# A change to a kernel

A Trainium2 kernel in raw Bass. Each change is traced through the code before it is run; then its result is given, and at the end why.

## The inputs

From the reference program:

~~~python
D_MODEL = 1024
BATCH = 1
SEQ = 512
DEPTH = 1
EPS = 1e-6
CONV_WIDTH = D_MODEL
CONV_K = 3
GDN_HEADS = 8
GDN_DK = 128
GDN_DV = 128
GDN_CONV_K = 4
GDN_CHUNK = 64
GDN_QK = GDN_HEADS * GDN_DK
GDN_VW = GDN_HEADS * GDN_DV
D_FF = 256 * ((8 * D_MODEL // 3 + 255) // 256)
FFN_CONV_K = 3
IN_SPLITS = (CONV_WIDTH, CONV_WIDTH, CONV_WIDTH, GDN_QK, GDN_QK, GDN_VW, GDN_VW, GDN_HEADS, GDN_HEADS, D_MODEL, D_MODEL)
IN_WIDTH = sum(IN_SPLITS)
CHUNK = 64
HEAD_DIM = 64
POOL_WINDOWS = (2, 4, 8, 16)
POOL_WIDTH = D_MODEL // 4
POOL_GROUP = POOL_WIDTH // len(POOL_WINDOWS)
DSA_WIDTH = 3 * D_MODEL // 8
DSA_HEADS = DSA_WIDTH // HEAD_DIM
FOX_WIDTH = 3 * D_MODEL // 8
FOX_HEADS = FOX_WIDTH // HEAD_DIM
MIX_WIDTH = POOL_WIDTH + DSA_WIDTH + FOX_WIDTH
IDX_HEADS = 8
IDX_DIM = 32
DSA_TOPK_MAX = 256
DSA_QBLOCK = 32
FOX_QBLOCK = 128
RMS_EPS = 1e-6
IN_COLS = 2 * POOL_WIDTH + 4 * DSA_WIDTH + IDX_HEADS * IDX_DIM + IDX_DIM + IDX_HEADS + 4 * FOX_WIDTH + FOX_HEADS
def setup_inputs(seed=0):
    out = dict(first_inputs(seed))
    for name, value in second_inputs(seed + 1).items():
        if name != "x":
            out[name + "_2"] = value
    return out
def setup_inputs(seed=0):
    import zlib
    import numpy as np
    out = dict(_drawn_inputs(seed))
    spreads = {}
    factors = {'gdn_norm_g': 7.622, 'norm_ffn_g': 3.721, 'norm_g_2': 5.373, 'final_g_2': 2.808}
    for name, (base, spread) in spreads.items():
        noise = np.random.default_rng([zlib.crc32(name.encode()), seed]).standard_normal(out[name].shape)
        drawn = base * np.exp(spread * noise) if base else spread * noise
        out[name] = __import__('jax').numpy.asarray(drawn.astype(out[name].dtype))
    for name, factor in factors.items():
        out[name] = (out[name] * factor).astype(out[name].dtype)
    return out
~~~

## The kernel

This version passes the check below. Parts that the changes do not touch are left out, as marked.

~~~python
from contextlib import ExitStack
import concourse.bass as bass
from concourse import mybir
P = 128
F32 = mybir.dt.float32
F32R = mybir.dt.float32r
ALU = mybir.AluOpType
ACT = mybir.ActivationFunctionType
AX_X = mybir.AxisListType.X
ds = bass.ds
T = 512
TC = T // P
D = 1024
KD = D // P
HEADS = 8
FF = 2816
FB = FF // P
EPS = 1e-6
NEG = -1.0e30
A_BG, A_CG, A_XV, A_Q, A_K, A_V, A_Z = (i * D for i in range(7))
A_AB = 7 * D
A_GA = A_AB + 2 * HEADS
A_GB = A_GA + D
H_HI, H_LO = 0, KD
YA_HI, YA_LO = 2 * KD, 3 * KD
YB_HI, YB_LO = 4 * KD, 5 * KD
MIX_HI, MIX_LO = 2 * KD, 3 * KD
FF_CUT = (12, 10)
FF_HI, FF_LO = 2 * KD, 4 * KD
SLOTS_A = 4 * KD
C_G, C_NEGE, C_E, C_BETA, C_BKD, C_EL = (TC * i for i in range(6))
N_COL = 6 * TC
N_TAP = 3 * 4 + 3
R_MIX_G = 0
R_CONV_A = 8
R_CONV_G = 32
R_FFN_G = 128
R_CONV_F = 136
R_FIN_G = R_CONV_F + 3 * 2 * FB
R_G2 = R_FIN_G + 8
R_PSC = R_G2 + 8
R_GDN_G = R_PSC + 2
R_END = R_GDN_G + 1
PAR_DMAS = 13
HX = 6
GROUPS = HX
IDX_HEADS = 8
TOPK = 128
FILL, TAKEN = -3.0e38, -3.3e38
B_PV, B_PG, B_DQ, B_DK, B_DV, B_DG, B_IQ = 0, 256, 512, 896, 1280, 1664, 2048
B_IK, B_IW, B_FQ, B_FK, B_FV, B_FG, B_FF = 2304, 2336, 2344, 2728, 3112, 3496, 3880
B_END = B_FF + HX
SEL_AT = [P * c * (c + 1) // 2 for c in range(TC + 1)]
Z_UNITS = ([("thin", 0, 0), ("iq", 0, B_IQ), ("iq", 1, B_IQ + P)]
# ... lines 55 to 57 left out
W_ORDER = (5, 6, 7, 2, 3, 4, 0, 1)
MASKED = -3.0e38
def readers():
    n = {"act": 0, "dve": 0}
    out = []
    for what, _, _ in Z_UNITS:
        who = "dve" if what == "k" else "act"
        n[who] += 1
        out.append((who, n[who]))
    return out
Z_READER = readers()
def reads_of(what):
    return [count for (name, _, _), (_, count) in zip(Z_UNITS, Z_READER) if name == what]
Q_READ, V_READ, G_READ, PV_READ, PG_READ = (reads_of(w) for w in ("q", "v", "g", "pv", "pg"))
def schedule():
    at = {}
    put = lambda u, m, e: at.setdefault((u, m), []).append(e)
    put(1, 1, ("turn_iw",))
    put(2, 1, ("cum_f",))
    put(3, 1, ("turn_f",))
    todo = [(c, h) for c in range(1, TC) for h in range(IDX_HEADS)]
    for n, (c, h) in enumerate(todo):
        put((14 + n // 2) // 4, (14 + n // 2) % 4, ("score", n, c, h))
    rounds = [(r, c) for c in range(1, TC) for r in range(TOPK // 8)]
    for n, (r, c) in enumerate(rounds):
        put((20 + n) // 4, (20 + n) % 4, ("round", r, c))
    todo = {}
    for t in range(2 * GROUPS):
        start = 4 * 6 + 1 + 8 * t
        for c in range(TC):
            todo.setdefault(start + 2 * c + 2, []).append((5, ("weigh", c, t)))
            todo.setdefault(start + 2 * c + 4, []).append((0, ("t", c, t)))
            todo.setdefault(start + 2 * c, []).append((3, ("s", c, t)))
        todo.setdefault(start + 11, []).append((1, ("pv", 0, t)))
        if t % 2 == 0:
            todo.setdefault(start + 2, []).append((2, ("turn_v", t // 2)))
    last = len(Z_UNITS)
    todo.setdefault(4 * last - 4, []).append((4, ("pool", 0)))
    todo.setdefault(4 * last, []).append((4, ("pool", 1)))
    for slot in sorted(todo):
        for _, e in sorted(todo[slot], key=lambda x: x[0]):
            put(slot // 4, slot % 4, e)
    assert max(todo) == 4 * last
    return at
class Steps:
    def __init__(self, eng, sem):
        self.eng, self.sem, self.base, self.n = eng, sem, 0, 0
    def link(self, ins):
        ins.then_inc(self.sem, 1)
        self.n += 1
        self.eng.wait_ge(self.sem, self.base + self.n)
    def enter(self, i, per):
        self.at, self.base, self.n, self.per = self.base + self.n, self.base + self.n + i * per, 0, per
    def leave(self, turns):
        assert self.n == self.per, (self.n, self.per)
        self.base, self.n = self.at + turns * self.per, 0
def hybrid_block_kernel(nc, x, norm_mix_g, w_in, conv_a_w, gdn_conv_w, gdn_A_log, gdn_dt_bias, gdn_norm_g,
                        w_a_out, w_b_out, w_o, norm_ffn_g, w_up, ffn_conv_w, w_down, norm_final_g,
                        w_in_2, norm_g_2, pool_w_2, pool_scale_2, fox_bf_2, w_out_2, final_g_2, out):
    with ExitStack() as ctx:
        def sb(name, shape, dt=F32):
            return ctx.enter_context(nc.sbuf_tensor(name, shape, dt))
        def sem(name):
            return ctx.enter_context(nc.semaphore(name))
        raw = sb("raw", [P, 4, KD * P])
        whi = sb("whi", [P, 2, KD * P], F32R)
        wlo = sb("wlo", [P, 2, KD * P], F32R)
# ... lines 125 to 133 left out
        Kt = sb("Kt", [P, TC, P])
        Vt = sb("Vt", [P, TC, P])
        KT = sb("KT", [P, TC, P])
        QT = sb("QT", [P, TC, P])
        dec = sb("dec", [P, TC, P])
        LT = sb("LT", [P, TC, P])
        AT = sb("AT", [P, TC, P])
# ... lines 141 to 143 left out
        S = sb("S", [P, P])
# ... lines 145 to 147 left out
        ident = sb("ident", [P, P])
        ones = sb("ones", [P, P])
# ... lines 150 to 161 left out
        ss = sb("ss", [P, 4, TC])
        rr = sb("rr", [P, 8, TC])
        mhalf = sb("mhalf", [P, 2 * TC])
# ... lines 165 to 169 left out
        guard = nc.sbuf_tensor("act_b", [P, 2 * KD, T], F32R)
# ... lines 171 to 181 left out
        def slot(n):
            return act_a[:, n, :] if n < SLOTS_A else act_b[:, n - SLOTS_A, :]
        def flat(t):
            return t[:].rearrange("p c j -> p (c j)")
        def ring(g, what):
            return gate[:, 4 * (g % 2) + what, :]
# ... lines 188 to 197 left out
        gb = ctx.enter_context(nc.psum_tensor("gb", [P, 4, T], F32))
        gd = ctx.enter_context(nc.psum_tensor("gd", [P, 4, T], F32))
        xin = gate[:].rearrange("p (c a) t -> p c (a t)", c=TC)
        prow = Kt[:].rearrange("p c j -> p (c j)")
        def wide(ap):
            return ap.unsqueeze(2).to_broadcast([P, TC, P])
        def over(ap):
            return ap.unsqueeze(1).to_broadcast([P, TC, P])
        def halved(ap, l, right=0):
            w = 2 << l
            v = ap.rearrange("p (b j) -> p b j", j=2 * w)
            return v[:, :, right * w:right * w + w]
        def bank(t):
            return t.rearrange("p (c j) -> p c j", c=TC)
        raw_landed = [sem(f"raw_landed{i}") for i in range(4)]
        hi_ready = sem("hi_ready")
        split_ready = sem("split_ready")
# ... lines 215 to 222 left out
        masks_ready = sem("masks_ready")
# ... lines 224 to 229 left out
        xss_ready = sem("xss_ready")
        xr_ready = sem("xr_ready")
# ... lines 232 to 306 left out
        up_lo = sem("up_lo")
# ... lines 308 to 328 left out
        s_done = sem("s_done")
# ... lines 330 to 345 left out
        def blocks(w):
            return w[0].rearrange("(k p) n -> p k n", p=P)
        w_in_v, w_a_v, w_b_v, w_o_v = blocks(w_in), blocks(w_a_out), blocks(w_b_out), blocks(w_o)
        w_up_v, w_dn_v = blocks(w_up), blocks(w_down)
        N_AB = 0
        N_B = 1
        N_C1 = N_B + 8 * HEADS
        N_C2 = N_C1 + KD
        N_D = N_C2 + 2 * KD
        N_UP = [N_D + KD, 0]
        N_DN = [N_UP[0] + 2 * FF_CUT[0], 0]
        N_UP[1] = N_DN[0] + 2 * KD
        N_DN[1] = N_UP[1] + 2 * FF_CUT[1]
        N_Z = N_DN[1] + 2 * KD
        N_W = N_Z + len(Z_UNITS)
        plan = schedule()
        R_C2 = KD
        R_D = R_C2 + KD
        R_UP = [R_D + KD, R_D + KD + FF_CUT[0] + KD]
        R_DN = [R_UP[0] + FF_CUT[0], R_UP[1] + FF_CUT[1]]
        B_COLS = (A_Q, A_K, A_V, A_CG, A_XV, A_BG, A_GA, A_Z)
        block = ctx.enter_context(nc.Block())
        @block.sync
        def _(sp):
            def load(n, i, src, k=KD):
                if not isinstance(n, int) or n >= 4:
                    sp.wait_ge(split_ready, n - 3)
                dst = raw[:, i % 4, 0:k * P].rearrange("p (k n) -> p k n", k=k)
                sp.dma_start(dst, src).then_inc(raw_landed[i % 4], 16)
# ... lines 375 to 396 left out
            def column(less):
                return ds(sp.snap(past) + less, P)
            def head_loads(h):
                for s in range(8):
                    load(N_B + 8 * h + s, N_B + s, w_in_v[:, :, column(B_COLS[s] - 3 * P)])
                sp.reg_add(past, past, P)
# ... lines 403 to 431 left out
            for u, (what, g, c) in enumerate(Z_UNITS):
                n = N_Z + u
                if what == "thin":
                    sp.wait_ge(split_ready, n - 3)
                    dst = raw[:, n % 4, :].rearrange("p (k n) -> p k n", k=KD)
                    sp.dma_start(dst[:, :, 64:P], w2[:, :, B_END - 64:B_END]).then_inc(iw_extra, 16)
# ... lines 438 to 448 left out
            for i, k in enumerate(W_ORDER):
                n = N_W + i
                sp.wait_ge(split_ready, n - 3)
                sp.dma_start(raw[:, n % 4, :], w_out_2[0, k * P:k * P + P, :]).then_inc(raw_landed[n % 4], 16)
            for c in range(TC):
                sp.wait_ge(outs_ready, c + 1)
# ... lines 455 to 458 left out
        def _(pe):
            def unit(n, i, b, k0, rhs_hi, rhs_lo, kn=KD, first=True, last=True, parts=1, ready=None):
                pe.wait_ge(split_ready, n + 1)
                todo = []
                for k in range(kn):
# ... lines 464 to 468 left out
                for m, (l, r) in enumerate(todo):
                    if ready and m % 3 == 0:
                        pe.wait_ge(ready[0], ready[1] + m // 3 + 1)
                    ins = pe.matmul(gb[:, b, :], l, r, start=(first and m == 0), stop=(last and m == len(todo) - 1))
                    if m == len(todo) - 1:
# ... lines 474 to 476 left out
            def whole(*a, **k):
                for _ in unit(*a, **k):
                    pass
            def norm_sum(n, ring, start, stop, bank=0):
                pe.wait_ge(xsq_ready, n + 1)
                pe.matmul(gd[:, bank, :], ones[:], (cx, ca)[ring][:], start=start, stop=stop).then_inc(xsq_used, 1)
            def norm_spread(norm, banks=(1,)):
                pe.wait_ge(xr_ready, norm + 1)
                for i, b in enumerate(banks):
                    for c in range(TC):
                        ins = pe.matmul(gd[:, b, c * P:c * P + P], rr[:, 4 + i, c:c + 1].to_broadcast([P, P]), ident[:],
                                        start=True, stop=True)
                ins.then_inc(xrb_ready, 1)
            pe.wait_ge(masks_ready, 1)
            pe.wait_ge(x_landed, 16 * TC)
            for k in range(KD):
                if k >= 2:
                    pe.wait_ge(xT_ready, k - 1)
                for c in range(TC):
                    ins = pe.transpose(gd[:, 2 + k % 2, c * P:c * P + P], xin[:, c, k * P:k * P + P], ident[:])
                ins.then_inc(x_turned, 1)
                if k:
                    norm_sum(k - 1, (k - 1) % 2, k == 1, False)
            pe.wait_ge(par_landed, 16 * PAR_DMAS)
            for r in range((R_END + P - 1) // P):
                m = min(P, R_END - r * P)
                ins = pe.transpose(gd[:, 1, r * P:r * P + m], prow[0:m, r * P:r * P + P], ident[0:m, 0:m])
            ins.then_inc(par_turned, 1)
            norm_sum(KD - 1, 1, False, True)
            pe.wait_ge(par_ready, 1)
            norm_spread(0)
# ... lines 508 to 661 left out
            for j in range(KD):
                pe.wait_ge(out_read, R_D + (j - 3 if j >= 4 else -1 if j < 2 else 0))
                u = unit(N_D + j, N_D + j, j % 4, 0, MIX_HI, MIX_LO, parts=2, ready=(mix_lo, 0) if j == 0 else None)
                next(u)
                if j:
                    norm_sum(KD + j - 1, (j - 1) % 2, j == 1, False)
                for _ in u:
                    pass
            norm_sum(2 * KD - 1, 1, False, True)
            norm_spread(1)
            def down(f, i, sums=False):
                kh = FF_CUT[f] // 2
                for q in range(2):
                    pe.wait_ge(out_read, 2 * i + (R_DN[f] + q - 1))
                    for s in range(2):
                        pe.wait_ge(up_lo, f * FF_CUT[0] + kh * (s + 1))
                        whole(N_DN[f] + 4 * i + 2 * q + s, N_DN[f] + 2 * q + s, q,
                              s * kh, FF_HI, FF_LO, kn=kh, first=(s == 0), last=(s == 1))
                        if sums and s == 0 and not (isinstance(i, int) and i == 0 and q == 0):
                            stream_sums(2 * i + q - 1)
            def stream_sums(j):
                peeled = isinstance(j, int)
                for i, b in ((0, 0), (1, 2)):
                    norm_sum(2 * j + (2 * KD + i), i, peeled and j == 0, peeled and j == KD - 1, b)
            for f in range(2):
                with pe.Fori(0, FF_CUT[f] // 2) as i:
                    for q in range(2):
# ... lines 689 to 703 left out
            def beside(e):
# ... lines 705 to 710 left out
                elif what == "cum_f":
                    pe.wait_ge(f_ready, 1)
                    pe.matmul(gd[:, 3, 0:HX * TC], triu[:], sm[:, 0, 0:HX * TC], start=True, stop=False)
                    pe.matmul(gd[:, 3, 0:HX * TC], ones[:], sm[:, 1, 0:HX * TC], start=False, stop=True).then_inc(f_cum, 1)
                elif what == "turn_f":
                    pe.wait_ge(f_tok, 1)
# ... lines 717 to 792 left out
            def place(c, half):
                b = 2 * c + half
                return gb[:, b, :] if b < 4 else gd[:, b - 4, :]
# ... lines 796 to 803 left out
            for i, k in enumerate(W_ORDER):
                n = N_W + i
                pe.wait_ge(split_ready, n + 1)
                pe.wait_ge(m_lo, i + 1)
                for c in range(TC):
# ... lines 809 to 821 left out
        def _(sc):
            own = Steps(sc, act_order)
            def split(n, i, k=KD):
                sc.wait_ge(raw_landed[i % 4], (n + 4 - i % 4) * 4)
                if not isinstance(n, int) or n >= 2:
                    sc.wait_ge(unit_done, n - 1)
                sc.activation(whi[:, i % 2, 0:k * P], raw[:, i % 4, 0:k * P], ACT.Copy).then_inc(hi_ready, 1)
            def norm_square(n, ring, src, gain=1.0):
                if not isinstance(n, int) or n >= 2:
                    sc.wait_ge(xsq_used, n - 1)
                sc.activation((cx, ca)[ring][:], src, ACT.Square, scale=gain).then_inc(xsq_ready, 1)
            def norm_split(norm):
                for k in range(KD):
                    sc.wait_ge(hn_ready, KD * norm + k + 1)
                    sc.activation(act_a[:, H_HI + k, :], (qc, kc, vc)[k % 3][:], ACT.Copy).then_inc(hn_hi, 1)
            for k in range(KD):
                sc.wait_ge(x_turned, k + 1)
                sc.activation(xT[:, k, :], gd[:, 2 + k % 2, :], ACT.Copy).then_inc(xT_ready, 1)
                sc.wait_ge(xT_ready, k + 1)
                norm_square(k, k % 2, xT[:, k, :])
            split(N_AB, N_AB)
            norm_split(0)
            split(N_B, N_B)
            sc.wait_ge(unit_done, 1)
            sc.activation(Yb[:].rearrange("p c j -> p (c j)"), gb[:, 3, :], ACT.Copy).then_inc(ab_ready, 1)
            sc.wait_ge(abt_ready, 1)
            sc.activation(sm[:, 3, 0:32], sm[:, 2, 0:32], ACT.Exp, scale=-1.0)
            sc.activation(sm[:, 3, 32:64], sm[:, 2, 32:64], ACT.Exp, scale=-1.0)
            sc.activation(sm[:, 4, 0:HEADS], rows8[:, 0:HEADS], ACT.Exp).then_inc(ab_exp, 1)
            split(N_B + 1, N_B + 1)
            sc.wait_ge(gcum_sb, 1)
            sc.activation(sm[:, 8, 0:32], sm[:, 5, 0:32], ACT.Exp)
            sc.activation(sm[:, 9, 0:32], sm[:, 6, 0:32], ACT.Exp)
            sc.activation(sm[:, 10, 0:32], sm[:, 7, 0:32], ACT.Exp).then_inc(cols_exp, 1)
            def step(g, h):
# ... lines 857 to 863 left out
                elif g == 3:
                    for i, dst in ((0, KT), (1, QT)):
                        sc.wait_ge(back_done, 2 * h + 1 + i)
                        sc.activation(dst[:], bank(gd[:, i, :]), ACT.Copy,
                                      scale=(1.0, float(P) ** -0.5)[i]).then_inc(kt_ready, 1)
                elif g == 33:
                    sc.wait_ge(v_turned, h + 1)
# ... lines 871 to 876 left out
                elif 19 <= g <= 29:
                    c = (g - 18) // 3
                    what = (g - 18) % 3
                    if what == 0:
                        sc.wait_ge(rhs_ready, 3 * h + c)
                        sc.activation(ob[:, c, :], gd[:, 0, P:2 * P], ACT.Copy, scale=hc[:, C_E + c:C_E + c + 1]).then_inc(qs_ready, 1)
                    elif what == 1:
                        sc.wait_ge(vn_done, 4 * h + c + 1)
                        if c < TC - 1:
                            sc.activation(vd[:], gd[:, 3, 0:P], ACT.Copy,
                                          scale=hc[:, C_BKD + c:C_BKD + c + 1]).then_inc(vd_ready, 1)
                        sc.activation(vn[:], gd[:, 3, 0:P], ACT.Copy, scale=hc[:, C_BETA + c:C_BETA + c + 1]).then_inc(vn_ready, 1)
                elif g == 30:
                    sc.wait_ge(o_ready, 4 * h + 4)
# ... lines 891 to 895 left out
            def first_half(h, s):
                sc.wait_ge(unit_done, N_B + 8 * h + s + 1)
                if s < 3:
                    if s == 0:
                        sc.wait_ge(taps_ready, h + 1)
                    sc.activation((qc, kc, vc)[s][:], gb[:, s, :], ACT.Copy,
                                  scale=hw[:, 4 * s + 3:4 * s + 4]).then_inc(tap_first, 1)
                elif s == 3:
                    if not (isinstance(h, int) and h == 0):
                        sc.wait_ge(ya_lo, h)
                    sc.activation(cx[:], gb[:, 3, :], ACT.Copy).then_inc(cg_copied, 1)
                elif s == 6:
                    sc.activation(gate[:, ds(h, 1), :].rearrange("p a t -> p (a t)"), gb[:, 2, :], ACT.Tanh,
                                  scale=0.5).then_inc(ga_ready, 1)
                elif s == 7:
                    if not (isinstance(h, int) and h == 0):
                        sc.wait_ge(yb_ready, h)
                    sc.activation(zs[:], gb[:, 3, :], ACT.Silu).then_inc(z_ready, 1)
            def second_half(h, s):
                if s < 3:
                    sc.wait_ge(conv_done, 3 * h + s + 1)
                    dst = (qc, kc, vc)[s]
                    sc.activation(dst[:], dst[:], ACT.Silu).then_inc(conv_silu, 1)
                elif s == 5:
                    sc.wait_ge(ya_ready, h + 1)
                    sc.activation(act_a[:, ds(h + YA_HI, 1), :].rearrange("p a t -> p (a t)"), ca[:],
                                  ACT.Copy).then_inc(ya_hi, 1)
# ... lines 923 to 1042 left out
            def mixed(i, k):
                sc.wait_ge(ot_ready, i + 1)
                sc.activation(act_a[:, MIX_HI + k, :], ot[:], ACT.Copy).then_inc(m_hi, 1)
            def beside(e):
                what = e[0]
                if what == "turn_iw":
                    sc.wait_ge(iw_split, 1)
                    sc.activation(sm[:, 3, 0:HX * TC], sm[:, 2, 0:HX * TC], ACT.Exp, scale=-1.0).then_inc(f_exp, 1)
                elif what == "turn_f":
                    sc.wait_ge(f_turned, 1)
                    sc.activation(frow[:, 0, :], gd[0:HX, 2, :], ACT.Copy)
                    sc.activation(frow[:, 1, :], gd[0:HX, 2, :], ACT.Copy, scale=-1.0).then_inc(f_rows, 1)
                elif what == "score":
                    _, n, c, h = e
                    if n >= 2:
                        sc.wait_ge(relu_used, n - 1)
                    sc.wait_ge(score_done, n + 1)
                    sc.activation(relu[n % 2][:, 0:(c + 1) * P], gd[:, n % 2, 0:(c + 1) * P], ACT.Relu).then_inc(relu_ready, 1)
                elif what == "turn_v":
                    g = e[1]
                    sc.wait_ge(v_turn_done, g + 1)
                    if g == 1:
                        sc.wait_ge(xT_norm, KD)
                    if g >= 2:
                        sc.wait_ge(pv_done, 2 * (g - 1))
                    sc.activation(flat(vt[g % 2]), gd[:, 2, :], ACT.Copy).then_inc(v_ready, 1)
                elif what == "s":
                    _, c, t = e
                    n = TC * t + c
                    sc.wait_ge(max_ready, n + 1)
                    if n >= TC:
                        sc.wait_ge(p_turned, n - TC + 1)
                    elif n == 2:
                        sc.wait_ge(relu_used, (TC - 1) * IDX_HEADS)
                    w = (c + 1) * P
                    sc.activation(prob[c][:, 0:w], gd[:, c % 2, 0:w], ACT.Exp, bias=small[:, 8 + c:9 + c], scale=-1.0,
                                  accum_out=small[:, 12 + c:13 + c]).then_inc(exp_ready, 1)
                elif what == "t":
                    _, c, t = e
                    n = TC * t + c
                    sc.wait_ge(p_turned, n + 1)
                    if t and c == 0:
                        sc.wait_ge(pv_done, t)
                    sc.activation(pT[:, 0:c + 1, c * P:c * P + P],
                                  gd[:, 2, 0:(c + 1) * P].rearrange("p (j q) -> p j q", q=P), ACT.Copy).then_inc(pT_ready, 1)
                elif what == "pv":
                    t = e[2]
                    if t % 2:
                        mixed(t // 2, (5, 6, 7, 2, 3, 4)[t // 2])
# ... lines 1092 to 1110 left out
                    sc.wait_ge(osq, c)
                src = gb[:, 2 * c:2 * c + 2, :] if c < 2 else gd[:, 2 * c - 4:2 * c - 2, :]
                sc.activation(wk[:].rearrange("p (a n) -> p a n", a=2), src, ACT.Square,
                              accum_out=small[:, 16 + c:17 + c]).then_inc(osq, 1)
        @block.vector
        def _(dve):
            own = Steps(dve, dve_order)
            link = own.link
            def split(n, i, k=KD):
                dve.wait_ge(hi_ready, n + 1)
                dve.tensor_tensor(wlo[:, i % 2, 0:k * P], raw[:, i % 4, 0:k * P],
                                  whi[:, i % 2, 0:k * P].bitcast(F32), ALU.subtract).then_inc(split_ready, 1)
            def log1p(e, s, t, out_):
                link(dve.tensor_scalar(s, e, 2.0, None, ALU.add))
                link(dve.reciprocal(s, s))
                link(dve.tensor_tensor(s, s, e, ALU.mult))
                link(dve.tensor_tensor(t, s, s, ALU.mult))
                link(dve.tensor_scalar(out_, t, 1.0 / 17, None, ALU.mult))
                for c in range(15, 1, -2):
                    link(dve.scalar_tensor_tensor(out_, out_, 1.0 / c, t, ALU.add, ALU.mult))
                link(dve.scalar_tensor_tensor(out_, out_, 1.0, s, ALU.add, ALU.mult))
                link(dve.tensor_scalar(out_, out_, 2.0, None, ALU.mult))
            def sum_positions(b=0, tmp=Yb):
                link(dve.tensor_tensor(tmp[:], bank(gd[:, b, :]), over(ident[:]), ALU.mult))
                return dve.tensor_reduce(ss[:, b // 2, :], tmp[:], AX_X, ALU.add)
            def normalise(norm, g0, b=1):
                dve.wait_ge(xrb_ready, norm + 1)
                def low_part(k):
                    dve.wait_ge(hn_hi, KD * norm + k + 1)
                    dve.tensor_tensor(act_a[:, H_LO + k, :], (qc, kc, vc)[k % 3][:], act_a[:, H_HI + k, :].bitcast(F32),
                                      ALU.subtract).then_inc(h_ready, 1)
                for k in range(KD):
                    if k >= 3:
                        dve.wait_ge(h_ready, KD * norm + k - 2)
                    dve.scalar_tensor_tensor((qc, kc, vc)[k % 3][:], xT[:, k, :], par[:, g0 + k:g0 + k + 1], gd[:, b, :],
                                             ALU.mult, ALU.mult).then_inc(hn_ready, 1)
                    if k:
                        low_part(k - 1)
                low_part(KD - 1)
# ... lines 1150 to 1153 left out
            link(dve.tensor_tensor(par[:, R_G2:R_G2 + KD], par[:, R_G2:R_G2 + KD], par[:, R_FIN_G:R_FIN_G + KD], ALU.mult))
            dve.tensor_scalar(par[:, R_G2:R_G2 + KD], par[:, R_G2:R_G2 + KD], float(D) ** 0.5, None, ALU.mult)
            dve.tensor_scalar(par[:, R_GDN_G:R_GDN_G + 1], par[:, R_GDN_G:R_GDN_G + 1], float(P) ** 0.5, None, ALU.mult)
            for b in range(3):
                dve.tensor_copy(htaps[:, :, 4 * b:4 * b + 4],
                                par[:, R_CONV_G:R_CONV_G + 96].rearrange("p (k b h) -> p h b k", k=4, b=3)[:, :, b, :])
            link(dve.tensor_copy(htaps[:, :, 12:15],
                                 par[:, R_CONV_A:R_CONV_A + 24].rearrange("p (k h) -> p h k", k=3)))
            dve.wait_ge(xsq_used, KD)
            sum_positions().then_inc(xss_ready, 1)
            normalise(0, R_MIX_G)
            split(N_AB, N_AB)
            split(N_B, N_B)
            dve.wait_ge(ab_turned, 1)
            abt = bank(gd[:, 0, :])
            hct = lambda ap: ap.rearrange("p (h c) -> p h c", c=TC)
            link(dve.tensor_tensor(hct(sm[:, 1, 0:32]), abt[:, :, 0:HEADS].rearrange("p c h -> p h c"),
                                   rows8[:, HEADS:2 * HEADS].unsqueeze(2).to_broadcast([P, HEADS, TC]), ALU.add))
            link(dve.tensor_copy(hct(sm[:, 2, 32:64]), abt[:, :, HEADS:2 * HEADS].rearrange("p c h -> p h c")))
            link(dve.tensor_scalar(sm[:, 2, 0:32], sm[:, 1, 0:32], -1.0, None, ALU.mult))
            dve.tensor_tensor(sm[:, 2, 0:32], sm[:, 2, 0:32], sm[:, 1, 0:32], ALU.max).then_inc(abt_ready, 1)
            dve.wait_ge(ab_exp, 1)
            link(dve.tensor_scalar(sm[:, 3, 32:64], sm[:, 3, 32:64], 1.0, None, ALU.add))
# ... lines 1177 to 1186 left out
            link(dve.tensor_copy(sm[:, 6, 0:32], gd[:, 0, P:P + 32]))
            dve.tensor_tensor(sm[:, 7, 0:32], sm[:, 6, 0:32], sm[:, 5, 0:32], ALU.subtract).then_inc(gcum_sb, 1)
            dve.wait_ge(cols_exp, 1)
            cols = lambda at: hcols[:, :, at:at + TC]
# ... lines 1191 to 1196 left out
            def step(g, h):
                if g == 0:
# ... lines 1199 to 1201 left out
                    for i, src in ((0, Ti), (1, Ui)):
                        dve.wait_ge(sq_ready, 2 * h + 1 + i)
                        dve.tensor_reduce(ss[:, i, :], src[:], AX_X, ALU.add).then_inc(ss_ready, 1)
                elif g == 1:
                    dve.wait_ge(gb_done, h + 1)
                    link(dve.tensor_tensor(dec[:], bank(gd[:, 3, :]), wide(hc[:, C_G:C_G + TC]), ALU.subtract))
                    dve.tensor_tensor(dec[:], dec[:], over(negT[:]), ALU.add).then_inc(arg_ready, 1)
                elif g == 2:
                    for i, dst in ((0, Kt), (1, Yb)):
                        dve.wait_ge(r_ready, 2 * h + 1 + i)
                        dve.tensor_tensor(dst[:], bank(gd[:, i, :]), wide(rr[:, 2 + i, :]), ALU.mult).then_inc(tok_ready, 1)
                elif g == 4:
                    dve.wait_ge(kk_done, 2 * h + 1)
# ... lines 1215 to 1217 left out
                    link(dve.tensor_tensor(Ui[:], LT[:], over(negm1[:]), ALU.mult))
                    dve.tensor_tensor(Ui[:], Ui[:], over(ident[:]), ALU.add).then_inc(u_ready, 1)
                    dve.wait_ge(kk_done, 2 * h + 2)
                    dve.tensor_tensor(AT[:], bank(gd[:, 3, :]), dec[:], ALU.mult).then_inc(lt_ready, 1)
# ... lines 1222 to 1225 left out
                elif 7 <= g <= 18:
                    l = (g - 8) // 2
                    dve.wait_ge(z_done, 6 * h + l + 1)
                    if l < 5:
                        tl = halved(flat(Ti), l)
                        dve.tensor_tensor(tl, tl, halved(gd[:, 1, :], l), ALU.subtract).then_inc(t_ready, 1)
                    ur = halved(flat(Ui), l, 1)
                    dve.tensor_tensor(ur, ur, halved(gd[:, 2, :], l, 1), ALU.subtract).then_inc(u_ready, 1)
                elif 19 <= g <= 29:
                    c = (g - 18) // 3
# ... lines 1236 to 1269 left out
            def filter_a(h):
                for a in range(1, 3):
                    link(dve.scalar_tensor_tensor(ca[:, a:T], cx[:, 0:T - a], hw[:, 14 - a:15 - a], ca[:, a:T],
                                                  ALU.mult, ALU.add))
            def after(h, s):
# ... lines 1275 to 1283 left out
                elif s == 4:
                    dve.wait_ge(unit_done, N_B + 8 * h + s + 1)
                    dve.wait_ge(cg_copied, h + 1)
                    dve.tensor_tensor(cx[:], gb[:, 0, :], cx[:], ALU.mult).then_inc(cg_ready, 1)
                    dve.wait_ge(cg_ready, h + 1)
                    link(dve.tensor_scalar(ca[:], cx[:], hw[:, 14:15], None, ALU.mult))
                elif s == 5:
                    dve.wait_ge(unit_done, N_B + 8 * h + s + 1)
                    dve.tensor_tensor(ca[:], ca[:], gb[:, 1, :], ALU.mult).then_inc(ya_ready, 1)
                    dve.wait_ge(ya_hi, h + 1)
                    dve.tensor_tensor(act_a[:, ds(h + YA_LO, 1), :].rearrange("p a t -> p (a t)"), ca[:],
                                      act_a[:, ds(h + YA_HI, 1), :].rearrange("p a t -> p (a t)").bitcast(F32),
                                      ALU.subtract).then_inc(ya_lo, 1)
            def head(h, peeled):
                dve.tensor_copy(hw[:], htaps[:, ds(h, 1), :].rearrange("p a n -> p (a n)")).then_inc(taps_ready, 1)
# ... lines 1299 to 1332 left out
            with dve.Fori(0, KD // 2) as i:
                for q in range(2):
# ... lines 1335 to 1343 left out
                    dve.scalar_tensor_tensor(act_a[:, ds(2 * i + (MIX_LO + q), 1), :].rearrange("p a t -> p (a t)"), m[:], 0.5,
                                             act_a[:, ds(2 * i + (MIX_HI + q), 1), :].rearrange("p a t -> p (a t)").bitcast(F32),
                                             ALU.mult, ALU.subtract).then_inc(mix_lo, 1)
                    split(N_C2 + 4 * i + 2 * q + 3, N_C2 + 2 * q + 3)
            for j in range(KD):
                dve.wait_ge(unit_done, N_D + j + 1)
                dve.tensor_tensor(xT[:, j, :], xT[:, j, :], gb[:, j % 4, :], ALU.add).then_inc(out_read, 1)
                split(N_D + j + 2, N_D + j + 2)
            dve.wait_ge(xsq_used, 2 * KD)
            sum_positions().then_inc(xss_ready, 1)
            normalise(1, R_FFN_G)
            for f in range(2):
                with dve.Fori(0, FF_CUT[f] // 2) as i:
                    own.enter(i, 4)
                    for q in range(2):
                        for s in range(2):
                            j = 2 * i + (f * FF_CUT[0] + q)
                            dst = ((qc, kc), (vc, cx))[q][s]
                            dve.wait_ge(up_first, 2 * j + s + 1)
# ... lines 1363 to 1371 left out
                            if s == 1:
# ... lines 1373 to 1377 left out
                                dve.tensor_tensor(act_b[:, ds(2 * i + (FF_LO - SLOTS_A + q), 1), :].rearrange("p a t -> p (a t)"), g[:],
                                                  act_a[:, ds(2 * i + (FF_HI + q), 1), :].rearrange("p a t -> p (a t)").bitcast(F32),
                                                  ALU.subtract).then_inc(up_lo, 1)
                own.leave(FF_CUT[f] // 2)
                with dve.Fori(0, KD // 2) as i:
                    for q in range(2):
                        split(N_DN[f] + 4 * i + 2 * q + 2, N_DN[f] + 2 * q + 2)
                        dve.wait_ge(unit_done, N_DN[f] + 4 * i + 2 * q + 2)
                        xj = xT[:, ds(2 * i + q, 1), :].rearrange("p a t -> p (a t)")
                        dve.tensor_tensor(xj, xj, gb[:, q, :], ALU.add).then_inc(out_read, 1)
                        split(N_DN[f] + 4 * i + 2 * q + 3, N_DN[f] + 2 * q + 3)
            dve.wait_ge(xsq_used, 4 * KD)
            sum_positions(0, Yb)
            sum_positions(2, Kt).then_inc(xss_ready, 1)
            normalise(2, R_G2, 3)
            dve.wait_ge(pads_ready, 1)
            def beside(e):
                what = e[0]
                if what == "turn_iw":
                    dve.wait_ge(iw_turned, 1)
                    t = bank(gd[:, 2, :])
                    col = lambda i, k: sm[:, i, 0:TC * k].rearrange("p (c h) -> p c h", h=k)
                    dve.tensor_scalar(col(8, IDX_HEADS), t[:, :, B_IW - B_IK:B_IW - B_IK + IDX_HEADS], float(IDX_HEADS) ** -0.5, None, ALU.mult)
# ... lines 1401 to 1442 left out
                elif what == "s":
# ... lines 1444 to 1448 left out
                    else:
                        bias = selb[:, SEL_AT[c]:SEL_AT[c + 1]]
                        if t == HX and c == 0:
                            dve.wait_ge(sel_ready, TC - 1)
                    dve.wait_ge(s_done, n + 1)
                    dve.tensor_tensor_reduce(gd[:, c % 2, 0:w], gd[:, c % 2, 0:w], bias, -1.0, -MASKED, ALU.add,
                                             ALU.min, small[:, 8 + c:9 + c]).then_inc(max_ready, 1)
# ... lines 1456 to 1472 left out
            def low(i, k):
                dve.wait_ge(m_hi, i + 1)
                dve.tensor_tensor(act_a[:, MIX_LO + k, :], ot[:], act_a[:, MIX_HI + k, :].bitcast(F32),
                                  ALU.subtract).then_inc(m_lo, 1)
            def z_out(u):
                what, g, _ = Z_UNITS[u]
                if what == "k":
                    dve.wait_ge(unit_done, N_Z + u + 1)
                    if g >= 2:
                        dve.wait_ge(s_done, TC * 2 * (g - 1))
                    for i in range(2):
                        r = slice(64 * i, 64 * i + 64)
# ... lines 1485 to 1505 left out
            def pool_out(b):
                dve.wait_ge(pool_done, b + 1)
                dve.wait_ge(z_read, PG_READ[b])
                dve.wait_ge(m_lo, GROUPS + b)
                dve.scalar_tensor_tensor(ot[:], gb[:, (len(Z_UNITS) - 4 + b) % 4, :], par[:, R_PSC + b:R_PSC + b + 1], sg[b][:],
                                         ALU.mult, ALU.mult).then_inc(ot_ready, 1)
                low(GROUPS + b, b)
# ... lines 1513 to 1532 left out
                dve.scalar_tensor_tensor(outs[:, c % 2, :].rearrange("p (a n) -> p a n", a=2), src, small[:, 36 + c:37 + c],
                                         gfin[:].rearrange("p (a n) -> p a n", a=2), ALU.mult, ALU.mult).then_inc(outs_ready, 1)
        @block.gpsimd
        def _(pool):
            own = Steps(pool, pool_order)
            link = own.link
            def keep(out_, in_, pattern, base, mult, op=ALU.is_ge, fill=0.0):
                link(pool.affine_select(out=out_, in_=in_, pattern=pattern, compare_op=op, fill=fill,
                                        base=base, channel_multiplier=mult))
            link(pool.memset(ones[:], 1.0))
            pool.memset(ident[:], 0.0)
            pool.memset(negT[:], 0.0)
            pool.memset(mhalf[:], -0.5)
            pool.memset(eps_one[:], EPS)
            link(pool.memset(eps_head[:], P * EPS))
            pool.affine_select(out=ident[:], in_=ident[:], pattern=[[-1, P]], compare_op=ALU.not_equal, fill=1.0,
                               base=0, channel_multiplier=1).then_inc(masks_ready, 1)
            pool.wait_ge(masks_ready, 1)
            keep(triu[:], ones[:], [[1, P]], 0, -1)
            keep(tril[:], ones[:], [[-1, P]], 0, 1)
            keep(negT[:], negT[:], [[1, P]], 0, -1, fill=NEG)
            for l in range(6):
                w = 2 << l
                v = lev[:, l, :].rearrange("p (b j) -> p b j", j=w)
                keep(v, tril[:].rearrange("p (b j) -> p b j", j=w), [[w, P // w], [0, w]], w - 1, -1)
            for l in range(6):
                link(pool.tensor_tensor(lev[:, l, :], lev[:, l + 1, :] if l < 5 else tril[:], lev[:, l, :], ALU.subtract))
            keep(negm1[:].rearrange("p (b j) -> p b j", j=2), triu[:].rearrange("p (b j) -> p b j", j=2),
                 [[-2, P // 2], [0, 2]], 0, 1)
            pool.tensor_tensor(negm1[:], ident[:], negm1[:], ALU.subtract).then_inc(masks_ready, 1)
            def rsqrt(dst, src, tmp, scale):
                link(pool.tensor_scalar(tmp, src, scale, EPS, ALU.mult, ALU.add))
                return pool.tensor_tensor(dst, tmp, mhalf[:, 0:TC], ALU.pow)
            def model_norm(norm):
                pool.wait_ge(xss_ready, norm + 1)
                rsqrt(rr[:, 4, :], ss[:, 0, :], rr[:, 0, :], 1.0 / D).then_inc(xr_ready, 1)
            model_norm(0)
            def rsqrt_sum(dst, src, tmp, guard):
                link(pool.tensor_tensor(tmp, src, guard[:], ALU.add))
                return pool.tensor_tensor(dst, tmp, mhalf[:, 0:TC], ALU.pow)
            def head_a(h):
                pool.wait_ge(ss_ready, 2 * h + 1)
                rsqrt_sum(rr[:, 2, :], ss[:, 0, :], rr[:, 0, :], eps_one).then_inc(r_ready, 1)
                pool.wait_ge(ss_ready, 2 * h + 2)
                rsqrt_sum(rr[:, 3, :], ss[:, 1, :], rr[:, 1, :], eps_one).then_inc(r_ready, 1)
                pool.wait_ge(hc_ready, h + 1)
                pool.wait_ge(dec_ready, h + 1)
                pool.tensor_tensor(LT[:], dec[:], wide(hc[:, C_BETA:C_BETA + TC]), ALU.mult).then_inc(decb_ready, 1)
            def head_b(h):
                pool.wait_ge(oss_ready, h + 1)
                rsqrt_sum(rr[:, 5, :], ss[:, 2, :], rr[:, 6, :], eps_head).then_inc(or_ready, 1)
            head_a(0)
            with pool.Fori(1, HEADS) as h:
# ... lines 1586 to 1602 left out
            for g in range(2):
                for i in range(2):
                    rows = slice(64 * i, 64 * i + 64)
                    window = 2 << (2 * g + i)
                    link(pool.memset(small[rows, 32 + g:33 + g], 1.0 / window))
                    for t in range(16):
                        ins = pool.memset(small[rows, 48 + 16 * g + t:49 + 16 * g + t], 1.0 / min(t + 1, window))
                    link(ins)
            pool.wait_ge(xss_ready, 3)
            link(pool.tensor_scalar(rr[:, 0, :], ss[:, 0, :], 1.0 / D, EPS, ALU.mult, ALU.add))
            link(pool.tensor_scalar(rr[:, 2, :], rr[:, 0, :], EPS * D, None, ALU.mult))
            link(pool.tensor_tensor(rr[:, 1, :], rr[:, 2, :], ss[:, 1, :], ALU.add))
            pool.tensor_tensor(rr[:, 4:6, :], rr[:, 0:2, :], mhalf[:].rearrange("p (a c) -> p a c", a=2),
                               ALU.pow).then_inc(xr_ready, 1)
            pool.memset(pw[:], 0.0).then_inc(late_clear, 1)
            link(pool.memset(cbias[:], 0.0))
            keep(cbias[:, T - P:T], cbias[:, T - P:T], [[-1, P]], 0, 1, fill=NEG)
            link(pool.memset(selb[:, 0:P], 0.0))
            pool.memset(selb[0:64, 64:P], NEG).then_inc(pads_ready, 1)
            pool.wait_ge(f_rows, 1)
            def decay_rows(g):
                for i in range(2):
                    r = 64 - 64 * i
                    h = 2 * g + i
                    pool.dma_start(ring(g, i)[r + 32:r + 33, :], frow[h:h + 1, 0, :]).then_inc(f_put[g], 16)
                    pool.dma_start(ring(g, 2 + i)[r:r + 1, :], frow[h:h + 1, 1, :]).then_inc(f_put[g], 16)
            decay_rows(0)
            decay_rows(1)
            pool.wait_ge(xrb_kept, 1)
            for k in range(KD):
                pool.wait_ge(hn_ready, 2 * KD + k + 1)
                link(pool.tensor_scalar(xT[:, k, :], xT[:, k, :], par[:, R_FIN_G + k:R_FIN_G + k + 1], None, ALU.mult))
                pool.tensor_tensor(xT[:, k, :], xT[:, k, :], flat(Vt), ALU.mult).then_inc(xT_norm, 1)
            pool.wait_ge(s_done, TC * 2)
            decay_rows(2)
            for c in range(TC):
                pool.wait_ge(osq, c + 1)
                link(pool.tensor_scalar(small[:, 40 + c:41 + c], small[:, 16 + c:17 + c], 1.0 / D, EPS, ALU.mult, ALU.add))
                pool.tensor_tensor(small[:, 36 + c:37 + c], small[:, 40 + c:41 + c], mhalf[:, 0:1], ALU.pow).then_inc(orr, 1)
_INS = ["x", "norm_mix_g", "w_in", "conv_a_w", "gdn_conv_w", "gdn_A_log", "gdn_dt_bias", "gdn_norm_g", "w_a_out",
        "w_b_out", "w_o", "norm_ffn_g", "w_up", "ffn_conv_w", "w_down", "norm_final_g", "w_in_2", "norm_g_2",
        "pool_w_2", "pool_scale_2", "fox_bf_2", "w_out_2", "final_g_2"]
def kernel(**inputs):
    import numpy as _np
    import concourse.bacc as _bacc
# ... lines 1648 to 1651 left out
    for name in _INS:
        a = _np.ascontiguousarray(inputs[name])
        arrays[f"in_{name}_dram"] = a
        args.append(nc.dram_tensor(f"in_{name}_dram", a.shape, _mybir.dt.from_np(a.dtype), kind="ExternalInput").ap())
    args.append(nc.dram_tensor("out_0_dram", (1, T, D), F32, kind="ExternalOutput").ap())
# ... lines 1657 to 1660 left out
~~~

## The check

Each version is built for the chip and then run in the instruction-level simulator with its race detector on. The run must end, and the outputs must be finite and agree with the reference within bounds. A version can fail by a data race, a semaphore race, a deadlock, NaN or inf, wrong values, a read of memory that it has not written, or a refusal by the build. The simulator fills memory that was never written with NaN and refuses most reads of bytes that still belong to an earlier tile. The race detector takes semaphore waits and drains, with what follows from them, as order. Queue order serves between TensorE's matmuls and transposes, except in the row-tile case below; on another engine it does not order a compute instruction's write after an earlier compute instruction's read, whatever the distance. It also counts as data races, when nothing orders them, two engines on one PSUM bank and 32-partition quadrant, reads included; two matmuls from different row tiles of one tiling mode into one bank and quadrant; and two Pool instructions in which different Q7 cores both read or both write the same 16 partitions, the cores being counted from each operand's start partition. A wait on an engine's compute instruction covers its earlier compute instructions. Most reads of SBUF or PSUM bytes last written under another tensor's name are refused, padding included.

## Change 1, to the kernel above

~~~diff
--- before.py
+++ after.py
@@ -90,7 +90,7 @@
             todo.setdefault(start + 2 * c, []).append((3, ("s", c, t)))
         todo.setdefault(start + 11, []).append((1, ("pv", 0, t)))
         if t % 2 == 0:
-            todo.setdefault(start + 2, []).append((2, ("turn_v", t // 2)))
+            todo.setdefault(start + 3, []).append((2, ("turn_v", t // 2)))
     last = len(Z_UNITS)
     todo.setdefault(4 * last - 4, []).append((4, ("pool", 0)))
     todo.setdefault(4 * last, []).append((4, ("pool", 1)))
@@ -358,6 +358,7 @@
         N_DN[1] = N_UP[1] + 2 * FF_CUT[1]
         N_Z = N_DN[1] + 2 * KD
         N_W = N_Z + len(Z_UNITS)
+        POOL_SPLITS = range(N_Z + 9, N_Z + 20)
         plan = schedule()
         R_C2 = KD
         R_D = R_C2 + KD
@@ -495,6 +496,8 @@
                 for c in range(TC):
                     ins = pe.transpose(gd[:, 2 + k % 2, c * P:c * P + P], xin[:, c, k * P:k * P + P], ident[:])
                 ins.then_inc(x_turned, 1)
+                if k == 1:
+                    pe.wait_ge(masks_ready, 2)
                 if k:
                     norm_sum(k - 1, (k - 1) % 2, k == 1, False)
             pe.wait_ge(par_landed, 16 * PAR_DMAS)
@@ -674,9 +677,11 @@
                 for q in range(2):
                     pe.wait_ge(out_read, 2 * i + (R_DN[f] + q - 1))
                     for s in range(2):
-                        pe.wait_ge(up_lo, f * FF_CUT[0] + kh * (s + 1))
+                        if s == 0:
+                            pe.wait_ge(up_lo, f * FF_CUT[0] + kh)
                         whole(N_DN[f] + 4 * i + 2 * q + s, N_DN[f] + 2 * q + s, q,
-                              s * kh, FF_HI, FF_LO, kn=kh, first=(s == 0), last=(s == 1))
+                              s * kh, FF_HI, FF_LO, kn=kh, first=(s == 0), last=(s == 1),
+                              ready=(up_lo, f * FF_CUT[0] + kh) if q == 0 and s == 1 else None)
                         if sums and s == 0 and not (isinstance(i, int) and i == 0 and q == 0):
                             stream_sums(2 * i + q - 1)
             def stream_sums(j):
@@ -840,8 +845,8 @@
                 sc.wait_ge(xT_ready, k + 1)
                 norm_square(k, k % 2, xT[:, k, :])
             split(N_AB, N_AB)
+            split(N_B, N_B)
             norm_split(0)
-            split(N_B, N_B)
             sc.wait_ge(unit_done, 1)
             sc.activation(Yb[:].rearrange("p c j -> p (c j)"), gb[:, 3, :], ACT.Copy).then_inc(ab_ready, 1)
             sc.wait_ge(abt_ready, 1)
@@ -1117,7 +1122,11 @@
             own = Steps(dve, dve_order)
             link = own.link
             def split(n, i, k=KD):
+                if isinstance(n, int) and n in POOL_SPLITS:
+                    return
                 dve.wait_ge(hi_ready, n + 1)
+                if isinstance(n, int) and n - 1 in POOL_SPLITS:
+                    dve.wait_ge(split_ready, n)
                 dve.tensor_tensor(wlo[:, i % 2, 0:k * P], raw[:, i % 4, 0:k * P],
                                   whi[:, i % 2, 0:k * P].bitcast(F32), ALU.subtract).then_inc(split_ready, 1)
             def log1p(e, s, t, out_):
@@ -1132,7 +1141,9 @@
                 link(dve.tensor_scalar(out_, out_, 2.0, None, ALU.mult))
             def sum_positions(b=0, tmp=Yb):
                 link(dve.tensor_tensor(tmp[:], bank(gd[:, b, :]), over(ident[:]), ALU.mult))
-                return dve.tensor_reduce(ss[:, b // 2, :], tmp[:], AX_X, ALU.add)
+                link(dve.tensor_reduce(ss[:, b // 2, :], tmp[:], AX_X, ALU.add))
+            def mean_square():
+                return dve.tensor_scalar(rr[:, 0, :], ss[:, 0, :], 1.0 / D, EPS, ALU.mult, ALU.add)
             def normalise(norm, g0, b=1):
                 dve.wait_ge(xrb_ready, norm + 1)
                 def low_part(k):
@@ -1160,10 +1171,11 @@
             link(dve.tensor_copy(htaps[:, :, 12:15],
                                  par[:, R_CONV_A:R_CONV_A + 24].rearrange("p (k h) -> p h k", k=3)))
             dve.wait_ge(xsq_used, KD)
-            sum_positions().then_inc(xss_ready, 1)
-            normalise(0, R_MIX_G)
+            sum_positions()
+            mean_square().then_inc(xss_ready, 1)
             split(N_AB, N_AB)
             split(N_B, N_B)
+            normalise(0, R_MIX_G)
             dve.wait_ge(ab_turned, 1)
             abt = bank(gd[:, 0, :])
             hct = lambda ap: ap.rearrange("p (h c) -> p h c", c=TC)
@@ -1350,7 +1362,8 @@
                 dve.tensor_tensor(xT[:, j, :], xT[:, j, :], gb[:, j % 4, :], ALU.add).then_inc(out_read, 1)
                 split(N_D + j + 2, N_D + j + 2)
             dve.wait_ge(xsq_used, 2 * KD)
-            sum_positions().then_inc(xss_ready, 1)
+            sum_positions()
+            mean_square().then_inc(xss_ready, 1)
             normalise(1, R_FFN_G)
             for f in range(2):
                 with dve.Fori(0, FF_CUT[f] // 2) as i:
@@ -1388,7 +1401,9 @@
                         split(N_DN[f] + 4 * i + 2 * q + 3, N_DN[f] + 2 * q + 3)
             dve.wait_ge(xsq_used, 4 * KD)
             sum_positions(0, Yb)
-            sum_positions(2, Kt).then_inc(xss_ready, 1)
+            link(mean_square())
+            sum_positions(2, Kt)
+            dve.scalar_tensor_tensor(rr[:, 1, :], rr[:, 0, :], EPS * D, ss[:, 1, :], ALU.mult, ALU.add).then_inc(xss_ready, 1)
             normalise(2, R_G2, 3)
             dve.wait_ge(pads_ready, 1)
             def beside(e):
@@ -1539,15 +1554,15 @@
             def keep(out_, in_, pattern, base, mult, op=ALU.is_ge, fill=0.0):
                 link(pool.affine_select(out=out_, in_=in_, pattern=pattern, compare_op=op, fill=fill,
                                         base=base, channel_multiplier=mult))
-            link(pool.memset(ones[:], 1.0))
-            pool.memset(ident[:], 0.0)
+            link(pool.memset(ident[:], 0.0))
+            pool.affine_select(out=ident[:], in_=ident[:], pattern=[[-1, P]], compare_op=ALU.not_equal, fill=1.0,
+                               base=0, channel_multiplier=1).then_inc(masks_ready, 1)
+            pool.memset(ones[:], 1.0).then_inc(masks_ready, 1)
+            pool.wait_ge(masks_ready, 2)
             pool.memset(negT[:], 0.0)
             pool.memset(mhalf[:], -0.5)
             pool.memset(eps_one[:], EPS)
             link(pool.memset(eps_head[:], P * EPS))
-            pool.affine_select(out=ident[:], in_=ident[:], pattern=[[-1, P]], compare_op=ALU.not_equal, fill=1.0,
-                               base=0, channel_multiplier=1).then_inc(masks_ready, 1)
-            pool.wait_ge(masks_ready, 1)
             keep(triu[:], ones[:], [[1, P]], 0, -1)
             keep(tril[:], ones[:], [[-1, P]], 0, 1)
             keep(negT[:], negT[:], [[1, P]], 0, -1, fill=NEG)
@@ -1560,12 +1575,9 @@
             keep(negm1[:].rearrange("p (b j) -> p b j", j=2), triu[:].rearrange("p (b j) -> p b j", j=2),
                  [[-2, P // 2], [0, 2]], 0, 1)
             pool.tensor_tensor(negm1[:], ident[:], negm1[:], ALU.subtract).then_inc(masks_ready, 1)
-            def rsqrt(dst, src, tmp, scale):
-                link(pool.tensor_scalar(tmp, src, scale, EPS, ALU.mult, ALU.add))
-                return pool.tensor_tensor(dst, tmp, mhalf[:, 0:TC], ALU.pow)
             def model_norm(norm):
                 pool.wait_ge(xss_ready, norm + 1)
-                rsqrt(rr[:, 4, :], ss[:, 0, :], rr[:, 0, :], 1.0 / D).then_inc(xr_ready, 1)
+                pool.tensor_tensor(rr[:, 4, :], rr[:, 0, :], mhalf[:, 0:TC], ALU.pow).then_inc(xr_ready, 1)
             model_norm(0)
             def rsqrt_sum(dst, src, tmp, guard):
                 link(pool.tensor_tensor(tmp, src, guard[:], ALU.add))
@@ -1609,9 +1621,6 @@
                         ins = pool.memset(small[rows, 48 + 16 * g + t:49 + 16 * g + t], 1.0 / min(t + 1, window))
                     link(ins)
             pool.wait_ge(xss_ready, 3)
-            link(pool.tensor_scalar(rr[:, 0, :], ss[:, 0, :], 1.0 / D, EPS, ALU.mult, ALU.add))
-            link(pool.tensor_scalar(rr[:, 2, :], rr[:, 0, :], EPS * D, None, ALU.mult))
-            link(pool.tensor_tensor(rr[:, 1, :], rr[:, 2, :], ss[:, 1, :], ALU.add))
             pool.tensor_tensor(rr[:, 4:6, :], rr[:, 0:2, :], mhalf[:].rearrange("p (a c) -> p a c", a=2),
                                ALU.pow).then_inc(xr_ready, 1)
             pool.memset(pw[:], 0.0).then_inc(late_clear, 1)
@@ -1635,6 +1644,11 @@
                 pool.tensor_tensor(xT[:, k, :], xT[:, k, :], flat(Vt), ALU.mult).then_inc(xT_norm, 1)
             pool.wait_ge(s_done, TC * 2)
             decay_rows(2)
+            pool.wait_ge(split_ready, POOL_SPLITS[0])
+            for n in POOL_SPLITS:
+                pool.wait_ge(hi_ready, n + 1)
+                pool.tensor_tensor(wlo[:, n % 2, :], raw[:, n % 4, :], whi[:, n % 2, :].bitcast(F32),
+                                   ALU.subtract).then_inc(split_ready, 1)
             for c in range(TC):
                 pool.wait_ge(osq, c + 1)
                 link(pool.tensor_scalar(small[:, 40 + c:41 + c], small[:, 16 + c:17 + c], 1.0 / D, EPS, ALU.mult, ALU.add))
~~~

### Trace

1. The hunks, in order.
- `schedule`: `turn_v` moves from `start + 2` to `start + 3`; PSUM `gd[:, 2]`, `vt`.
- `POOL_SPLITS = range(N_Z + 9, N_Z + 20)`: 11 weight blocks.
- PE start: a wait on `masks_ready` 2 at k == 1.
- `down`: the second-half `up_lo` wait becomes per-k through `ready`.
- ACT: `split(N_B, N_B)` goes before `norm_split(0)`.
- DVE `split`: skips those 11 blocks, waits on `split_ready` once after them.
- DVE: `sum_positions` links its reduce; `mean_square` writes `rr[:, 0]`; norm 2 writes `rr[:, 1]`; the two first splits precede `normalise(0)`.
- Pool: `ident` first, then `ones`; `masks_ready` now counts to 3; `rsqrt` and three norm-2 instructions go.
- Pool tail: after `decay_rows(2)`, the 11 splits write `wlo` and increment `split_ready`.

2. `turn_v`. With start = 25 + 8t, it moves from slot 27 + 8t to 28 + 8t: for t = 0 from (6,3) to (7,0), for t = 10 to slot 108, (27,0). Does it cut between another writer and reader of `gd[:, 2]`? The printed reader is ACT's "t", at start + 4 for c = 0 and, for the previous t and c = 3, at start + 2. The new slot lies between them, as the old priority did. In slot start + 3 the earlier `pv` has priority 1 and runs first on every engine. PE's own "t" and "turn_v" bodies are left out, so nothing more is claimed. `pv` for the same t is at start + 11, still later. The last slot is 25 + 88 + 11 = 124, which is `4 * last` with 31 Z units, as the assertion allows.

3. Masks. PE waits 1 before using `ident`, whose `affine_select` makes the first increment after a linked memset. The second increment is on the `ones` memset; PE's first use is `norm_sum(0)` at k == 1, after the wait for 2. `negm1` now gives 3. Could an unseen wait for 2 pass too early? Pool's `xr_ready` increment in `model_norm(0)` follows the mask work in its queue, and PE's `norm_spread(0)` and then DVE's `xrb_ready` wait inherit it. DVE uses `negT` and `negm1` in head steps after that, so this order does not depend on the count.

4. Norm buffers. `mean_square` reads `ss[:, 0]` after the reduce is linked. For norm 0, Pool reads `rr[:, 0]` after `xss_ready` 1; `head_a(0)` overwrites it only after `ss_ready`, which comes from DVE behind `xrb_ready`, behind `xr_ready`. For norm 1, DVE's overwrite follows its `r_ready` waits for the last head. For norm 2, it follows `xrb_ready` 2. `rr[:, 1]` = `rr0 * EPS * D + ss1`, the old two steps combined, with `rr0` linked and `ss1` linked. The arithmetic is unchanged.

5. First splits. ACT's n = 1 needs `raw_landed[1]` at 16, and SP issues loads 0 to 3 without a split wait. DVE reaches both splits after publishing `xss_ready`, so Pool and PE go on. Does a PE unit lean on `split_ready` to cover `normalise(0)`? Its call is in left-out lines; `h_ready` exists for that data and nothing further can be shown.

6. `down`. For f = 0, kh = 6: s = 0 waits 6, then s = 1, q = 0 waits 7 through 12 at m = 0, 3, ..., 15. For f = 1, kh = 5: 17, then 18 through 22. q = 1 follows those waits on PE. The interleaving of `todo` is partly left out, but `ready=(mix_lo, 0)` uses the same m // 3 arithmetic on the same `unit`. The up units of each f precede its `down` on PE, so these waits can be met.

7. The Pool tail. The new loop is reached only past `pool.wait_ge(s_done, TC * 2)`, that is `s_done` at 8. DVE waits `s_done` at n + 1 with n = TC * t + c, so value 8 belongs to c = 3, t = 1. Its slot is 33 + 6 = 39, plan entry (9, 3). For t = 0 the slots are 25, 27, 29, 31; for t = 1 they are 33, 35, 37, 39. By the end of entry (8, 3), slot 35, only 6 scores have been issued.

8. Who splits unit 9's weights? DVE returns at once for n = N_Z + 9, so DVE brings `split_ready` to N_Z + 9 with blocks 0 to N_Z + 8. The next increment, to N_Z + 10, is Pool's alone. PE's `unit` for Z unit 9 opens with `pe.wait_ge(split_ready, n + 1)`, which asks for N_Z + 10.

9. Question: can PE issue entries (9, 1) and (9, 3) before that wait? The PE Z loop is left out, so the mapping of plan entries must come from printed lines. `turn_iw` at (1, 1) consumes the output of unit 0, the thin one. The assertion puts the last entry at (31, 0), after unit 30, and `pool_out(1)` there needs `PG_READ[1]`, a read of a late Z unit. So entry (u, m) belongs beside unit u, m being its part. A generator's wait is emitted at its first `next`, before part 0 is done; entries 1 and 3 come later. An entry run beside a later unit would only be worse.

10. The cycle: PE stands at unit 9 for `split_ready` N_Z + 10; Pool would supply it but stands at `s_done` 8; the seventh and eighth `s_done` increments are PE instructions at slots 37 and 39, behind the wait in PE's in-order stream. DVE cannot help, since its next split, N_Z + 20, waits for `split_ready` at N_Z + 20. SP and ACT only follow `split_ready` and `unit_done`.

11. The rest of the Pool splits: `hi_ready` n + 1 covers the ACT write of `whi` and its `unit_done` wait, hence reuse of `wlo`. Operands are SBUF only, which GpSimd may access. `split_ready` increments pass from DVE to Pool and back by waits, so no wait is met by mixed increments.

12. Weighing: every other place closes or rests on unseen lines. The cycle at Z unit 9 is certain on every schedule if entry (9, 3) runs inside unit 9, as the plan's end points indicate. The forecast is that the run stops with PE, Pool and then the others waiting for ever.

Verdict before the run: it deadlocks (chance of passing: 9 in 100).

### Result

The version deadlocked.

~~~text
DeadlockException: Deadlock detected!
simulate(): machine quiescent with 48 timeline(s) still parked — deadlock:
  core 0 I-3065: parked on SemWait { wait: SyncWait { sync_type: semaphore, id: 105, ant_name: Some("split_ready"), wait_mode: sem_ge_imm, wait_value: Some(183), wait_reg: None }, receive_overhead_ns: 29 }
  core 0 I-5303: parked on SemWait { wait: SyncWait { sync_type: semaphore, id: 226, ant_name: Some("p_turned"), wait_mode: sem_ge_imm, wait_value: Some(5), wait_reg: None }, receive_overhead_ns: 4 }
  core 0 I-533: parked on SemWait { wait: SyncWait { sync_type: semaphore, id: 105, ant_name: Some("split_ready"), wait_mode: sem_ge_imm, wa
~~~

## Trying a fix

Step 10 found it: `split_ready` 183 is N_Z + 10 with N_Z = 173, and ACT's `p_turned` 5 is likely "t" n = 4, slot 37. The third line is cut. Pool must split block N_Z + 9 before waiting for `s_done` 8; this keeps all eleven Pool splits.

~~~diff
--- before.py
+++ after.py
@@ -1643,6 +1643,4 @@
                 link(pool.tensor_scalar(xT[:, k, :], xT[:, k, :], par[:, R_FIN_G + k:R_FIN_G + k + 1], None, ALU.mult))
                 pool.tensor_tensor(xT[:, k, :], xT[:, k, :], flat(Vt), ALU.mult).then_inc(xT_norm, 1)
-            pool.wait_ge(s_done, TC * 2)
-            decay_rows(2)
             pool.wait_ge(split_ready, POOL_SPLITS[0])
             for n in POOL_SPLITS:
@@ -1650,4 +1648,7 @@
                 pool.tensor_tensor(wlo[:, n % 2, :], raw[:, n % 4, :], whi[:, n % 2, :].bitcast(F32),
                                    ALU.subtract).then_inc(split_ready, 1)
+                if n == POOL_SPLITS[0]:
+                    pool.wait_ge(s_done, TC * 2)
+                    decay_rows(2)
             for c in range(TC):
                 pool.wait_ge(osq, c + 1)
~~~

Pool brings `split_ready` to 183 first, so PE can issue unit 9 and entries (9, 1) and (9, 3), giving `s_done` 8. Block N_Z + 10 is needed only by unit 10, and `decay_rows(2)` keeps its wait well before t = 4. The counts stay the same. The left-out PE loop could place (9, 3) later, and a race that DVE's former splits covered may appear; success is still likelier. Chance of passing: 77 in 100.

The patched version passed the check.

The run confirms that Pool's split of block 182 ahead of the `s_done` wait removes the deadlock; it was not run on a chip. The patch cures the fault and gives up no Pool split, though `decay_rows(2)` now follows block 182's split. "Pool must split" is too strong: DVE could take that block. "needed only by unit 10" is false: SP's load of block 187 waits for `split_ready` 184. The placement of (9, 3) was a guess at left-out lines.

## Why change 1 failed

The rule comes from the code: the semaphore waits form a cycle, since the increment that PE needs stands in Pool's queue behind a wait that only later PE instructions can meet. In the kernel before the change the same `s_done` wait stood, but DVE made every split, so no split that PE waits for stood behind it. A chip would hang too (not run).

The trace in hindsight. The forecast was right, by the real cause. Steps 8 to 10 decided it, with the count of six scores from step 7.

Step 10 is false in "SP and ACT only follow `split_ready` and `unit_done`": ACT's printed "t" also waits for `p_turned`. That wait follows PE as well, so the cycle stands.

Step 9 placed entry (9, 3) inside unit 9 without PE's Z loop, which is left out. The parked values and the pass of the patched version agree with that placement. The doubts left in steps 2 and 5 about unseen lines did not cause this stop, and the patched version keeps those changes.

To carry over. When work is moved from one engine to another, list every wait standing before it in the new engine's queue, and check that each of them can be met without anything that itself waits for the moved increment.
